# A change to a kernel

A Trainium2 kernel in Tile. Each change is traced through the code before it is run; then its result is given, and at the end why.

## The inputs

From the reference program:

~~~python
D_MODEL = 1024
BATCH = 1
SEQ = 256
DEPTH = 2
GRID_W = 64
CTX_LEN = 256
NORM_EPS = 1e-6
N_MOD = 6
D_RNN = 1024
LRU_HEADS = 16
LRU_BW = D_RNN // LRU_HEADS
LRU_C = 8.0
CONV_W = 4
CONV_LEFT = 2
RET_HEADS = 8
RET_DK = 64
RET_DV = 128
RET_CHUNK = 128
ATT_HEADS = 16
ATT_KV_HEADS = 4
ATT_HD = 64
ATT_WIN = 128
ATT_BLOCK = 128
ROPE_BASE = 10000.0
N_GROUPS = 4
EXPERTS_PER_GROUP = 8
N_EXPERTS = N_GROUPS * EXPERTS_PER_GROUP
TOP_K = 2
D_EXPERT = 512
MOE_BLOCK = 128
N_BRANCHES = 3
IN_SPLITS = (D_RNN, D_RNN, RET_HEADS * RET_DK, RET_HEADS * RET_DK, RET_HEADS * RET_DV,
             RET_HEADS * RET_DV, ATT_HEADS * ATT_HD, ATT_KV_HEADS * ATT_HD, ATT_KV_HEADS * ATT_HD,
             N_BRANCHES * D_MODEL)
D_IN = sum(IN_SPLITS)
CTX_STATE_PARTS = (0, 3, 4, 7, 8)
kernel_name = 'hybrid_lru_retention_swa_hmoe_dit'
~~~

The reference program's inputs, by name, type and shape:

~~~text
x: float32 [1, 256, 1024]
c: float32 [1, 1024]
ctx: float32 [1, 256, 1024]
c_ctx: float32 [1024]
w_mod: float32 [2, 1024, 6144]
b_mod: float32 [2, 6144]
norm1_g: float32 [2, 1024]
norm2_g: float32 [2, 1024]
w_in: float32 [2, 1024, 9728]
lru_conv_w: float32 [2, 4, 1024]
lru_conv_b: float32 [2, 1024]
lru_wa: float32 [2, 2, 16, 64, 64]
lru_ba: float32 [2, 2, 1024]
lru_wx: float32 [2, 2, 16, 64, 64]
lru_bx: float32 [2, 2, 1024]
lru_lambda: float32 [2, 2, 1024]
ret_lambda: float32 [2, 2, 8]
attn_sink: float32 [2, 16]
w_branch_a: float32 [2, 1024, 1024]
w_branch_b: float32 [2, 1024, 1024]
w_branch_c: float32 [2, 1024, 1024]
w_out: float32 [2, 1024, 1024]
router_group_w: float32 [2, 1024, 4]
router_group_b: float32 [2, 4]
router_expert_w: float32 [2, 1024, 32]
router_expert_b: float32 [2, 32]
expert_w_gate: float32 [2, 32, 1024, 512]
expert_w_up: float32 [2, 32, 1024, 512]
expert_w_down: float32 [2, 32, 512, 1024]
final_norm_g: float32 [1024]
~~~

## The kernel

This version passes the check below. Parts that the changes do not touch are left out, as marked.

~~~python
import collections
import math
from contextlib import ExitStack
import numpy as np
import concourse.bass as bass
import concourse.tile as tile
from concourse import mybir
from concourse._compat import with_exitstack
F32 = mybir.dt.float32
F32R = mybir.dt.float32r
I32 = mybir.dt.int32
AF = mybir.ActivationFunctionType
ALU = mybir.AluOpType
AX = mybir.AxisListType
P = 128
D = 1024
KT = D // P
SEG = 256
# ... lines 19 to 23 left out
NE = 32
DE = 512
CAP = 64
# ... lines 27 to 30 left out
def _const_table():
    f32 = np.float32
    cols, at = [], {}
    def put(name, a):
        a = np.asarray(a, f32).reshape(P, -1)
        at[name] = (sum(c.shape[1] for c in cols), a.shape[1])
# ... lines 37 to 66 left out
    put("io", np.broadcast_to(np.arange(1, CAP + 1)[None, :], (P, CAP)))
    put("ip", (p % CAP + 1)[:, None])
    return np.ascontiguousarray(np.concatenate(cols, axis=1)), at
@with_exitstack
def body(ctx: ExitStack, tc: tile.TileContext, A, cst, at, out):
    nc = tc.nc
    sb = ctx.enter_context(tc.tile_pool(name="sb", bufs=1))
    psp = ctx.enter_context(tc.tile_pool(name="psp", bufs=8, space=bass.MemoryType.PSUM))
    BUFS = {"uT": 4, "yhl": 4, "y32": 2, "mg": 2, "raw": 2, "ws": 6, "dc": 1, "t4": 7, "t2": 11, "da": 1}
    SIZE = {"uT": 2048, "yhl": 2048, "y32": 2048, "mg": 2048, "raw": 2048, "ws": 1024, "dc": 2048, "t4": 1024,
            "t2": 512, "da": 640}
    cnt = [0]
    def T(tag, shape, dt=F32, name=None):
        cnt[0] += 1
        n = int(np.prod(shape[1:]))
        if tag in BUFS:
            assert n <= SIZE[tag], (tag, shape)
            return sb.tile(list(shape), dt, tag=tag, bufs=BUFS[tag], name=f"{name or tag}_{cnt[0]}",
                           padded_shape=[P, *shape[1:]] if shape[0] != P else None)
        return sb.tile(list(shape), dt, tag=tag, name=f"{name or tag}_{cnt[0]}")
    def S(shape, dt=F32, name="sm", bufs=2):
        cnt[0] += 1
        return sb.tile(list(shape), dt, tag=name, bufs=bufs, name=f"{name}_{cnt[0]}")
    def PS(shape, name="ps"):
        cnt[0] += 1
        return psp.tile(list(shape), F32, tag="ps", bufs=8, name=f"{name}_{cnt[0]}")
# ... lines 93 to 123 left out
    hd = tc.dram_tile([SEG, D], F32, name="h_dram")
    hx = tc.dram_tile([2 * SEG, D], F32, name="h_mid_dram")
    def src_rows(L, t):
        if L == 0:
            return A["ctx"][0, t * P:(t + 1) * P] if t < 2 else A["x"][0, (t - 2) * P:(t - 1) * P]
        return hd[(t - 2) * P:(t - 1) * P]
    class Dense:
        def __init__(self, seq):
            self.seq, self.at, self.raws, self.parts, self.held = seq, 0, {}, {}, 0
        def halves(self, i, kh):
            self.load(i)
            raw = self.raws[i][:, 4 * kh:4 * kh + 4]
            hi = T("ws", [P, 4, 256], F32R, name="whi")
            lo = T("ws", [P, 4, 256], F32R, name="wlo")
# ... lines 138 to 144 left out
        def load(self, upto):
            for i in range(len(self.raws), min(upto + 1, len(self.seq))):
                w2d, c0 = self.seq[i]
                self.raws[i] = T("raw", [P, 8, 256])
                nc.sync.dma_start(self.raws[i], w2d[:, c0:c0 + 256].rearrange("(k p) n -> p k n", p=P))
# ... lines 150 to 153 left out
        def ahead(self):
            self.load(self.at + 1)
            self.split(self.at)
        def step(self):
# ... lines 158 to 160 left out
            self.load(i + 2)
            self.split(i + 1)
            return self.parts[i]
        def T(self, x, n0, n1):
            xhi, xlo = x
            his, los = self.step()
            ps = [PS([P, n1 - n0], "pT") for _ in range(2)]
            for kh in range(2):
                for j in range(2):
                    for k in range(4):
                        kk = 4 * kh + k
                        wh, wl = his[kh][:, k, j * P:(j + 1) * P], los[kh][:, k, j * P:(j + 1) * P]
                        pe.matmul(ps[j], wh, xhi(kk)[:, n0:n1], start=kk == 0, stop=False)
                        pe.matmul(ps[j], wh, xlo(kk)[:, n0:n1], start=False, stop=False)
                        pe.matmul(ps[j], wl, xhi(kk)[:, n0:n1], start=False, stop=kk == 7)
                    tick()
            return ps
        def first(self, x):
            xhi, xlo = x
            self.load(1)
            ps = [[PS([P, 512], "pT") for _ in range(2)] for _ in range(2)]
            for kh in range(2):
# ... lines 183 to 185 left out
                for c in range(2):
                    hi = T("ws", [P, 4, 256], F32R, name="whi")
                    lo = T("ws", [P, 4, 256], F32R, name="wlo")
# ... lines 189 to 191 left out
                if kh:
                    self.at = 2
                    self.parts = {0: None, 1: None}
                    self.load(3)
# ... lines 196 to 208 left out
        def N(self, x, t0, t1):
# ... lines 210 to 212 left out
            for b in range(t0 // 2, t1 // 2):
# ... lines 214 to 225 left out
    def dense_list(L):
        w, seq = A["w_in"][L], []
# ... lines 228 to 232 left out
        def br(x, nm):
            return [s for dc in range(4) for s in ((w, C_GATE + D * x + 256 * dc), (A[nm][L], 256 * dc))]
# ... lines 235 to 239 left out
        return seq + [(A["w_out"][L], 256 * n) for n in range(4)]
# ... lines 241 to 244 left out
    nc.sync.dma_start(craw[:, 0], A["c"].rearrange("b (p k) -> p (b k)", k=8))
    nc.sync.dma_start(craw[:, 1], A["c_ctx"].rearrange("(p k) -> p k", k=8))
# ... lines 247 to 250 left out
    hs = {}
    for t in range(4):
        hs[t] = T("t4", [P, D], name="h0")
        nc.sync.dma_start(hs[t], src_rows(0, t))
    def load_mod0(i, half, kq, tag):
        w = T(tag, [P, 4, 512], name="wmod")
        nc.sync.dma_start(w, A["w_mod"][0, :, i * D + 512 * half:i * D + 512 * half + 512]
                          .rearrange("(p k) n -> p k n", k=8)[:, 4 * kq:4 * kq + 4])
        return w
    def load_mod(L, i, kq, tag):
        w = T(tag, [P, 2, D], name="wmod")
        nc.sync.dma_start(w, A["w_mod"][L, :, i * D:(i + 1) * D]
                          .rearrange("(p k) n -> p k n", k=8)[:, 2 * kq:2 * kq + 2])
        return w
    def load_bias(L, i):
        bt = T("t2", [P, SEG], name="bmod")
        pool.memset(bt, 0.0)
        for m in range(2):
            src = A["b_mod"][L, i * D:(i + 1) * D]
# ... lines 270 to 276 left out
    rows, lam_all = [T("t2", [96, P], name="rows") for _ in range(DEPTH)], T("t2", [P, 64], name="lam")
    sinkb = sb.tile([P, 32], F32, tag="sinkb", name="sinkb")
    def load_small(n):
        if n == 2:
            for dst, nm in ((lam_all[:, 32:64], "ret_lambda"), (sinkb, "attn_sink")):
                nc.sync.dma_start(dst, bass.AP(tensor=A[nm].tensor, offset=A[nm].offset, ap=[[0, P], [1, 32]]))
            return
        L = 0 if n < 2 else 1
        for o, nr, nm in (((0, 8, "norm1_g"), (8, 32, "lru_conv_w"), (40, 8, "lru_conv_b")) if n == 0 else
# ... lines 286 to 288 left out
            src = A[nm][L] if len(A[nm].shape) == 2 else A[nm][L].rearrange("j d -> (j d)")
            nc.sync.dma_start(rows[L][o:o + nr, :], src.rearrange("(r c) -> r c", c=P))
    for n, tag in enumerate(["yhl"] * 4 + ["y32"] * 2 + ["mg"] * 2):
        half, i, kq = n // 4, 1 - n // 2 % 2, n % 2
        wmod[i, half, kq] = load_mod0(i, half, kq, tag)
# ... lines 294 to 297 left out
        if n in (3, 5):
            dns[0].load(n // 2 - 1)
    vec = []
    def vectors(L):
        ps = PS([P, 96])
# ... lines 303 to 340 left out
    mod_d = [[tc.dram_tile([2, D], F32, name=f"modd{L}_{i}") for i in range(6)] for L in range(DEPTH)]
    modT = [[None] * 6 for _ in range(DEPTH)]
    def mod_vec(L, i):
        ps = PS([P, SEG], "psmod")
        bt = None
        for kh in range(2):
            ws = [load_mod(L, i, 2 * kh + n, "mg") for n in range(2)]
# ... lines 348 to 350 left out
            for k in range(4):
                for g in range(4):
                    tc.keep_in_program_order(
                        pe.matmul(ps[32 * g:32 * g + 32], sT[:, 4 * kh + k], ws[k // 2][:, k % 2, g * SEG:(g + 1) * SEG],
# ... lines 355 to 371 left out
    def mod_half(half):
        pss = [PS([P, P], "psmod") for _ in range(2)]
        for i in (1, 0):
            for kq in range(2):
                w = wmod.pop((i, half, kq))
                for k in range(4):
                    for g in range(4):
                        pe.matmul(pss[i][32 * g:32 * g + 32], sT[:, 4 * kq + k], w[:, k, g * P:(g + 1) * P],
                                  start=kq + k == 0, stop=kq == 1 and k == 3, tile_position=(0, 32 * g))
# ... lines 381 to 389 left out
    def bcast(dst, dram_row):
        nc.sync.dma_start(dst, bass.AP(tensor=dram_row.tensor, offset=dram_row.offset, ap=[[0, P], [1, D]]))
    soon, pend, fills, ticks, rate = collections.deque(), collections.deque(), [iter(())], [0], [1.0]
    def tick():
# ... lines 394 to 396 left out
        for _ in range(int(ticks[0] * rate[0]) - int((ticks[0] - 1) * rate[0])):
# ... lines 398 to 406 left out
    def staged(units, step):
# ... lines 408 to 411 left out
        return [[f for _, _, f in sorted(rows[n], key=lambda r: r[:2])] for n in range(min(rows), max(rows) + 1)]
# ... lines 413 to 418 left out
    def rope_T(ps, scale, n0, kind, name, then=None, dst=None):
        x = T("t2", [P, 512], name=name) if dst is None else dst
        act.activation(x[:, n0:], ps, AF.Copy, scale=scale)
        def rest():
            pr = PS([P, SEG], "prot")
            pe.matmul(pr, C("rot" + kind), x[:, SEG:], start=True, stop=True)
            tmp = T("t2", [P, SEG], name="rtmp")
            dve.tensor_mul(tmp, pr, C("sin" + kind))
            dve.tensor_mul(x[:, SEG:], x[:, SEG:], C("cos" + kind))
            dve.tensor_add(x[:, SEG:], x[:, SEG:], tmp)
# ... lines 429 to 432 left out
    def rms_scale(x, junk):
# ... lines 434 to 436 left out
        rsqrt(rs, ss, 1.0 / D, 1)
        return rs
    def norm1(L, hs):
        xs = {}
        xt = [T("uT", [P, 2, D], name="xn") for _ in range(2)]
        rs = {}
        xs = {t: xt[t // 2][:, t % 2] for t in range(4)}
        if L:
            s4, r4 = S([P, 4, 2], name="n1s", bufs=1), S([P, 4, 1], name="n1r", bufs=1)
            for n in range(2):
                cc = slice(512 * n, 512 * n + 512)
                for t in range(4):
                    act.activation(xs[t][:, cc], hs[t][:, cc], AF.Square, accum_out=s4[:, t, n:n + 1])
            for b in range(2):
                sl = slice(2 * b, 2 * b + 2)
                dve.tensor_reduce(r4[:, sl], s4[:, sl], axis=AX.X, op=ALU.add)
                rsqrt(r4[:, sl], r4[:, sl], 1.0 / D, 2)
            for t in range(4):
                tc.keep_in_program_order(dve.tensor_scalar(xs[t], hs[t], r4[:, t], None, op0=ALU.mult))
        for t in range(0 if L else 5):
            if t < 4:
                rs[t] = rms_scale(hs[t], xs[t])
            if t:
                if t % 2:
                    act.activation(xs[t - 1], hs[t - 1], AF.Copy, scale=rs[t - 1])
                else:
                    dve.tensor_scalar(xs[t - 1], hs[t - 1], rs[t - 1], None, op0=ALU.mult)
        hi, lo = [], []
        for _ in range(2):
            hi.append(T("uT", [P, 4, 512], F32R, name="uhi"))
            lo.append(T("uT", [P, 4, 512], F32R, name="ulo"))
        us, early = {}, modT[L][0] is None
        pss = [PS([P, 4, P], "psu") for _ in range(8)]
# ... lines 470 to 506 left out
    def load_lru_w(L, c):
# ... lines 508 to 512 left out
        for di in range(2):
            for ty, nm in enumerate(("lru_wa", "lru_wx")):
                for par in range(2):
                    nc.sync.dma_start(
                        wb[64 * par:64 * par + 64, :, 2 * di + ty, 64 * par:64 * par + 64],
                        A[nm][L, di, 4 * c + par:4 * c + 4:2].rearrange("k i j -> i k j"))
    def lru(L, dn, u, q0, between):
        vt = vec[L]
        y = [T("y32", [P, 4, 512], name="ya") for _ in range(2)]
# ... lines 522 to 525 left out
    def lru_block(L, dn, x, q0, vt, y, c):
        px, py = dn.first(x) if dn.at == 0 and q0 == 0 else (dn.T(x, 0, 512), None)
# ... lines 528 to 563 left out
        py = py or dn.T(x, q0, 512)
# ... lines 565 to 577 left out
        def scan(kk):
            Tt, Q, G = st["T"], st["Q"], st["G"]
            k, hs = 2 * c + kk, []
            for di in range(2):
# ... lines 582 to 592 left out
                hs.append(h)
            dve.tensor_add(hs[0][:, q0:], hs[0][:, q0:], hs[1][:, q0:])
            dve.scalar_tensor_tensor(y[k // 4][:, k % 4, q0:], hs[0][:, q0:], 0.25, ges[kk], op0=ALU.mult, op1=ALU.mult)
# ... lines 596 to 601 left out
    def retention(L, dn, x, q0):
        t0 = q0 // P
        s0 = q0 // SEG
        nt = 4 - t0
        z, mf, mb = C("z"), C("mf"), C("mb")
        st, H = {}, [{} for _ in range(8)]
# ... lines 608 to 641 left out
        def value(h, ts):
# ... lines 643 to 645 left out
            for t in ts:
                ops = [(d["sA"][:, jt, (t - t0) * P:(t - t0 + 1) * P], jt) for jt in range(2)]
# ... lines 648 to 651 left out
        def norm(h):
# ... lines 653 to 656 left out
            for t in range(t0, 4):
                dve.bn_stats(st6[:, t], py[:, t])
                dve.bn_aggr(mv[:, t], st6[:, t])
            rsqrt(rs[:, t0:], mv[:, t0:, 1:2], 1.0, nt)
            sgh = d["sg"][:, :, hh * P:(hh + 1) * P]
            yc = T("t2", [P, 4, P], name="ryc")
            dve.tensor_sub(yc[:, t0:], py[:, t0:], mv[:, t0:, 0:1].to_broadcast([P, nt, P]))
            dve.tensor_mul(sgh, sgh, rs[:, t0:].to_broadcast([P, nt, P]))
            dve.tensor_mul(sgh, sgh, yc[:, t0:])
        def put(h):
            d, hh = H[h], h % 2
            if "y" not in st:
                st["y"] = [T("y32", [P, 4, 512], name="yb") for _ in range(2)]
            pt = PS([P, 4, P], "pryT")
            for t in range(t0, 4):
                pe.transpose(pt[:, t], d["sg"][:, t - t0, hh * P:(hh + 1) * P], ident)
            act.activation(st["y"][h // 4][:, h % 4, q0:], pt[:, t0:].rearrange("p t n -> p (t n)"), AF.Copy, scale=0.5)
# ... lines 674 to 679 left out
        def keys(c):
            pk = dn.T(x, 0, 512)
            kt = T("t4", [P, 2, 512], name="rk2") if L else [T("t2", [P, 512], name="rk") for _ in range(2)]
# ... lines 683 to 692 left out
        def gates(pr):
            sg = T("t2", [P, 2, 256], name="rg") if L else T("t4", [P, 4, 256], name="rg")
            for b, ps in enumerate(dn.N(x, t0, 4)):
# ... lines 696 to 714 left out
    def attention(L, dn, x, q0):
        t0 = q0 // P
        pk = dn.T(x, 0, 512)
        ks, ys, Q = [], {}, [None] * 4
        def stack(kr, i):
# ... lines 720 to 722 left out
            else:
                kk = [T("t4", [P, 2, 512], F32R, name="ak2") for _ in range(2)]
# ... lines 725 to 734 left out
        for b, ps in enumerate(dn.N(x, 0, 4)):
# ... lines 736 to 783 left out
        def put(G, g, s):
            if "y" not in ys:
                ys["y"] = [T("y32", [P, 4, 512], name="yc") for _ in range(2)]
# ... lines 787 to 800 left out
        for g in range(4):
            for s in range(q0 // SEG, 2):
                G = {}
                for hg in range(4):
                    ds = [{} for _ in range(1 if s == 0 else 2)]
                    def val(G=G, ds=ds, g=g, hg=hg, s=s):
                        value(G, [[ds[0]["pT"][:, 2 * i + kt] for kt in range(2)] for i in range(2)] if s == 0
                              else [[d["pT"][:, kt] for kt in range(4)] for d in ds], g, hg)
                    for i, d in enumerate(ds):
                        more = []
                        if i == len(ds) - 1:
# ... lines 812 to 862 left out
    def out_proj(L, dn, mm, q0, ex):
        t0 = q0 // P
        m2 = T("mg", [P, 2, D], name="mod2")
        for m in range(2 if L == 0 else 1):
            bcast(m2[:, m], mod_d[L][2][m])
        a2 = T("mg", [P, 2, D], name="a2")
        g2 = T("t4", [P, D], name="g2")
        bcast(g2, A["norm2_g"][L])
# ... lines 871 to 873 left out
        hs, vs, ss = {}, {}, S([P, 4, 4], name="vss", bufs=1)
        for t in range(t0, 4):
            hs[t] = T("t4", [P, D], name="h")
            nc.sync.dma_start(hs[t], src_rows(L, t))
        if L == 0:
            v01 = T("uT", [P, 2, D], name="v01")
            vs = {t: v01[:, t] for t in range(2)}
        vs.update((t, T("t4", [P, D], name="v")) for t in (2, 3))
        for nch in range(4):
            ps = dn.N(mm, t0, 4)
            if nch < 2:
                ex.load((7 if nch else 3) if L else (5 if nch else 1))
            for b in range(t0 // 2, 2):
                for i in range(2):
                    t = 2 * b + i
                    tmp = T("t2", [P, 256], name="otmp")
                    cc = slice(256 * nch, 256 * nch + 256)
                    dve.scalar_tensor_tensor(tmp, ps[b - t0 // 2][:, i], 0.5, m2[:, 1 - b, cc], op0=ALU.mult, op1=ALU.mult)
                    dve.tensor_add(hs[t][:, cc], hs[t][:, cc], tmp)
                    q = slice(32 * nch, 32 * nch + 32)
                    dve.tensor_mul(by_block(vs[t])[:, q], hs[t][:, cc].rearrange("p (q k) -> p q k", k=8),
                                   a2[:, 1 - b, cc].rearrange("p (q k) -> p q k", k=8))
                    act.activation(tmp, hs[t][:, cc], AF.Square, accum_out=ss[:, t, nch:nch + 1])
        return hs, vs, ss
    def onehot(R, qd, NTL):
        OH = T("ws", [P, NTL, 4, CAP], F32R, name="OH")
        dve.tensor_tensor(OH, C("io")[:, None, None, :].to_broadcast([P, NTL, 4, CAP]),
                          R[:, :, 4 * qd:4 * qd + 4].unsqueeze(3).to_broadcast([P, NTL, 4, CAP]), op=ALU.is_equal)
        return OH
    def norm2_router(L, vs, ss, q0, ex):
        t0 = q0 // P
        NTL = 4 - t0
        s2, s2n = T("raw", [P, 2, D], name="s2"), T("raw", [P, 2, D], name="s2n")
# ... lines 907 to 913 left out
        nc.sync.dma_start(wr[:, :, 0:4], A["router_group_w"][L].rearrange("(p k) n -> p k n", p=P))
        nc.sync.dma_start(wr[:, :, 4:36], A["router_expert_w"][L].rearrange("(p k) n -> p k n", p=P))
        br = S([P, 36], name="br", bufs=1)
        for o, n, nm in ((0, 4, "router_group_b"), (4, 32, "router_expert_b")):
            s = A[nm][L]
            nc.sync.dma_start(br[:, o:o + n], bass.AP(tensor=s.tensor, offset=s.offset, ap=[[0, P], [1, n]]))
        ex.load(10 if L else 8)
        vh = [T("uT", [P, 2, D], F32R, name="vhi") for _ in range(NTL // 2)]
        vl = [T("uT", [P, 2, D], F32R, name="vlo") for _ in range(NTL // 2)]
        lg = T("t2", [P, NTL, 36], name="lg")
        def part(tl, eng):
            hi, lo, v = vh[tl // 2][:, tl % 2], vl[tl // 2][:, tl % 2], vs[t0 + tl]
# ... lines 926 to 928 left out
        for b in range(t0 // 2, 2):
            sl = slice(2 * b, 2 * b + 2)
            dve.tensor_reduce(rs[:, sl], ss[:, sl], axis=AX.X, op=ALU.add)
            rsqrt(rs[:, sl], rs[:, sl], 1.0 / D, 2)
# ... lines 933 to 935 left out
        for b in range(NTL // 2):
            vT = {}
            for tl in (2 * b, 2 * b + 1):
                for kh in range(2):
                    ps = PS([P, 4, P], "pvT")
                    for k in range(4):
                        kk = 4 * kh + k
                        pe.transpose(ps[:, k], vs[t0 + tl][:, kk * P:(kk + 1) * P], ident)
                    vT[tl, kh] = T("t2", [P, 4, P], name="vT")
                    (dve.tensor_copy if kh and t0 + tl > 1 else act.copy)(vT[tl, kh], ps)
            for tl in (2 * b, 2 * b + 1):
                for k in range(8):
                    pe.matmul(pl[:, tl], vT[tl, k // 4][:, k % 4], wr[:, k], start=k == 0, stop=k == 7)
        for tl in range(NTL - 2):
            part(tl, dve)
# ... lines 951 to 995 left out
        for tl in range(NTL):
            pe.transpose(pt[:, tl], R[:, tl], ident)
# ... lines 998 to 1023 left out
        dve.tensor_scalar(nb, ct, float(CAP), None, op0=ALU.is_gt)
        for m in range(2, NTL * P // CAP):
            dve.tensor_scalar(tm, ct, float(CAP * m), None, op0=ALU.is_gt)
# ... lines 1027 to 1031 left out
        dve.tensor_scalar(bs, bs, float(CAP), float(-CAP), op0=ALU.mult, op1=ALU.add)
        ov = t3(NE, "ov", 1)
        dve.tensor_scalar(ov, R, float(CAP), None, op0=ALU.is_gt)
# ... lines 1035 to 1044 left out
        ni = S([1, 1], I32, name="ni", bufs=1)
        dve.tensor_copy(ni, en[0:1, NE - 1:NE])
        return dict(OH=OH, vh=vh, vl=vl, R=R, RT=RT, W2=W2, V12=V12, w12=w12, en=en, ni=ni, NTL=NTL, t0=t0)
    class Experts:
        def __init__(self, L, slots):
            self.L, self.slots, self.tiles = L, slots, []
# ... lines 1051 to 1058 left out
            self.tags, ring = [], collections.deque(slots)
# ... lines 1060 to 1064 left out
        def load(self, n):
            for i in range(len(self.tiles), min(n, len(self.seq))):
                e, kind, kh = self.seq[i]
                src = A["expert_w_" + kind][self.L, e].rearrange("(p k) n -> p k n", p=P)
                tag, ks = self.tags[i], []
                nt = 2 if tag in ("ws", "t4") else 1
                per = src.shape[1] // 2 // nt
                for t in range(nt):
                    w = T(tag, [P, per, src.shape[2]], name="we")
                    k0 = per * (nt * kh + t)
                    nc.sync.dma_start(w, src[:, k0:k0 + per])
                    ks += [w[:, k] for k in range(per)]
                self.tiles.append(ks)
        def get(self, e0, kind):
            i = self.seq.index((e0, kind, 0))
            self.load(i + 4)
            return [self.tiles[i + g] + self.tiles[i + 2 + g] for g in range(2)]
    def swiglu(pg, pu, wsl, n):
        th = T("t2", [P, DE], name="mth")
        act.activation(th[:n], pg[:n], AF.Tanh, scale=0.5)
        dve.scalar_tensor_tensor(th[:n], th[:n], 1.0, pg[:n], op0=ALU.add, op1=ALU.mult)
        hh = T("t2", [P, DE], name="mh")
# ... lines 1087 to 1089 left out
    def moe(L, r, ex, hs):
        NTL, t0 = r["NTL"], r["t0"]
        vh, vl, R, RT, W2 = r["vh"], r["vl"], r["R"], r["RT"], r["W2"]
        acc, NP = [], NE // 2
        keep = tc.keep_in_program_order
        def mm(*a, **k):
            keep(pe.matmul(*a, **k))
        if L:
            m5 = [T("t4", [P, D], name="mod5") for _ in range(NTL // 2)]
            for m in range(NTL // 2):
                bcast(m5[m], mod_d[L][5][m])
        else:
            for t in range(4):
                nc.sync.dma_start(hx[t * P:(t + 1) * P], hs[t])
        ex.load(len(ex.slots))
        OHs, xTs, sels, sl, hTs, ys = {}, {}, {}, {}, {}, {}
        def select(p):
            sels[p] = T("t2", [NE, 2, CAP], F32R, name="sel")
            dve.tensor_copy(sels[p], ident[:NE, 2 * p:2 * p + 2].unsqueeze(2).to_broadcast([NE, 2, CAP]))
        def gather(qd, kh):
            if kh == 0:
                OHs[qd] = r["OH"] if qd == 0 else onehot(R, qd, NTL)
                xTs[qd] = []
            OHf = OHs[qd].rearrange("p t e s -> p t (e s)")
            xT = T("ws", [P, 4, 256], name="xT")
            xTs[qd].append(xT)
            for kp in (2 * kh, 2 * kh + 1):
                ps = PS([P, 2, 256], "pxT")
                for i in range(2):
                    k = 2 * kp + i
                    n = 0
                    for tl in range(NTL):
                        for vv in (vh, vl):
                            mm(ps[:, i], vv[tl // 2][:, tl % 2, k * P:(k + 1) * P], OHf[:, tl],
                                      start=n == 0, stop=n == 2 * NTL - 1)
                            n += 1
                (act.copy if kp % 2 else dve.tensor_copy)(xT[:, 2 * (kp % 2):2 * (kp % 2) + 2], ps)
        def slots(p):
            e0, pi, OHf = 2 * p, p % 2, OHs[p // 2].rearrange("p t e s -> p t (e s)")
            pw = PS([P, 2, 2], "pwsl")
            for tl in range(NTL):
                mm(pw.rearrange("p e i -> p (e i)"), OHf[:, tl, pi * P:(pi + 1) * P],
                          W2[:, tl, e0:e0 + 2].rearrange("p e i -> p (e i)"), start=tl == 0, stop=tl == NTL - 1)
            wsl = S([P, 1], name="wsl", bufs=2)
            for g in range(2):
                dve.tensor_reduce(wsl[64 * g:64 * g + 64], pw[64 * g:64 * g + 64, g], axis=AX.X, op=ALU.add)
            prb = PS([P, NTL * P], "prb")
            mm(prb, sels.pop(p).rearrange("e g s -> e (g s)"), RT.rearrange("e t n -> e (t n)"),
                      start=True, stop=True)
            OHT = T("t2", [P, NTL * P], F32R, name="OHT")
            dve.tensor_scalar(OHT, prb, C("ip"), None, op0=ALU.is_equal)
            sl[p] = wsl, OHT
        def into(p):
            xT, pgu = xTs[p // 2], []
            for kind in ("gate", "up"):
                wts = ex.get(2 * p, kind)
                ps = PS([P, DE], "p" + kind)
                for k in range(8):
                    if p == 0 and kind == "gate" and k == 4:
                        gather(0, 1)
                    for g in range(2):
                        o = p % 2 * P + 64 * g
                        mm(ps[64 * g:64 * g + 64], xT[k // 4][:, k % 4, o:o + 64],
                                  wts[g][k], start=k == 0, stop=k == 7, tile_position=(0, 64 * g))
                pgu.append(ps)
            if p == 0:
                slots(0)
            hTs[p] = swiglu(*pgu, sl[p][0], P)
        def flip(p):
            pt = PS([P, 4, P], "phT")
            for f in range(4):
                keep(pe.transpose(pt[:, f], hTs[p][:, f * P:(f + 1) * P], ident))
            hTs[p] = T("t2", [P, 4, P], name="hT")
            act.copy(hTs[p], pt)
        def down(p):
            wts, hT = ex.get(2 * p, "down"), hTs.pop(p)
            yh, yl = T("t4", [P, D], F32R, name="myh"), T("t4", [P, D], F32R, name="myl")
            ys[p] = yh, yl
            for half in range(2):
                cc = slice(512 * half, 512 * half + 512)
                pd = PS([P, 512], "pdn")
                for f in range(4):
                    for g in range(2):
# ... lines 1173 to 1182 stand in the diff
        def combine(p):
            (yh, yl), OHT = ys.pop(p), sl.pop(p)[1]
            last = p >= NP - 2 and not L
            if p == NP - 2 and not L:
                for tl in range(NTL):
                    a, h = acc[tl // 2][:, tl % 2], hs[t0 + tl]
                    dve.tensor_mul(a, a, m5[1 if t0 + tl < 2 else 0])
                    dve.tensor_add(h, h, a)
            if not acc and not L:
                acc.extend(T("mg", [P, 2, D], name="acc") for _ in range(NTL // 2))
            for half in range(2):
                cc = slice(512 * half, 512 * half + 512)
                for tl in range(NTL):
                    ps = PS([P, 512], "pcb")
                    mm(ps, OHT[:, tl * P:(tl + 1) * P], yh[:, cc], start=True, stop=False)
                    mm(ps, OHT[:, tl * P:(tl + 1) * P], yl[:, cc], start=False, stop=True)
                    if L:
                        h = hs[t0 + tl][:, cc]
                        dve.tensor_add(h, h, ps)
                        continue
                    dst = acc[tl // 2][:, tl % 2, cc]
                    if last:
                        h = hs[t0 + tl][:, cc]
                        dve.tensor_mul(dst, ps, m5[1 if t0 + tl < 2 else 0][:, cc])
                        (pool if tl < NTL // 2 else dve).tensor_add(h, h, dst)
                    elif p == 0:
                        dve.tensor_copy(dst, ps)
                    else:
# ... lines 1211 to 1218 stand in the diff
            if p == NP - 2 and L == 0:
                m5 = [T("ws", [P, D], name="mod5") for _ in range(NTL // 2)]
                for m in range(NTL // 2):
                    bcast(m5[m], mod_d[L][5][m])
                for t in range(4):
                    hs[t] = T("t4", [P, D], name="h")
# ... lines 1225 to 1258 stand in the diff
            e1 = S([P, 1], name="e1f", bufs=1)
            dve.tensor_reduce(e1, ef, axis=AX.X, op=ALU.add)
            ei = S([1, 1], I32, name="ei", bufs=1)
            dve.tensor_scalar(ei, e1[0:1], float(NE - 1), None, op0=ALU.min)
            ev = nc.sync.value_load(ei[0:1, 0:1], min_val=0, max_val=NE - 1)
            vb = S([P, NTL, 2], name="vb", bufs=1)
            dve.tensor_scalar(vb, V12, base, None, op0=ALU.subtract)
            oh = [T("t2", [P, NTL, CAP], name="xoh") for _ in range(2)]
            for i in range(2):
                dve.tensor_tensor(oh[i], C("io")[:, None, :].to_broadcast([P, NTL, CAP]),
                                  vb[:, :, i:i + 1].to_broadcast([P, NTL, CAP]), op=ALU.is_equal)
            pw = PS([CAP, 2], "xpw")
            for i in range(2):
                for tl in range(NTL):
                    pe.matmul(pw[:, 0:1], oh[i][:, tl], w12[:, tl, i:i + 1], start=i + tl == 0,
                              stop=i == 1 and tl == NTL - 1)
            wsl = S([CAP, 1], name="xwsl", bufs=1)
            dve.tensor_scalar(wsl, pw[:, 0:1], 0.5, None, op0=ALU.mult)
            dve.tensor_add(oh[0], oh[0], oh[1])
            ohr = T("t2", [P, NTL, CAP], F32R, name="xohr")
            dve.tensor_copy(ohr, oh[0])
            pt = PS([CAP, NTL, P], "xpt")
            for tl in range(NTL):
                pe.transpose(pt[:, tl], oh[0][:, tl], ident)
            OHT = T("t2", [CAP, NTL, P], F32R, name="xOHT")
            dve.tensor_copy(OHT, pt)
            xT = T("t2", [P, 8, CAP], name="xxT")
            px = PS([P, 8, CAP], "xpx")
            for k in range(8):
                n = 0
                for tl in range(NTL):
                    for vv in (vh, vl):
                        pe.matmul(px[:, k], vv[tl // 2][:, tl % 2, k * P:(k + 1) * P], ohr[:, tl],
# ... lines 1292 to 1302 stand in the diff
                        pe.matmul(ps, xT[:, 2 * kq + k], w[:, k], start=kq + k == 0, stop=kq == 3 and k == 1)
                pgu[kind] = ps
            hh = swiglu(pgu["gate"], pgu["up"], wsl, CAP)
            pt = PS([P, 4, CAP], "xphT")
            for f in range(4):
# ... lines 1308 to 1324 stand in the diff
                    ps = PS([P, 512], "xpc")
                    pe.matmul(ps, OHT[:, tl], yh[:, cc], start=True, stop=False)
                    pe.matmul(ps, OHT[:, tl], yl[:, cc], start=False, stop=True)
                    dst = dsts[tl][:, cc]
                    dve.tensor_add(dst, dst, ps)
            dve.tensor_scalar(base, base, float(CAP), None, op0=ALU.add)
    def mod_steps():
        for L, i in [(0, 2), (0, 4), (0, 3), (0, 5)] + [(1, i) for i in range(6)]:
            yield from mod_vec(L, i)
    fills[0] = mod_steps()
    for L in range(DEPTH):
        q0 = 0 if L == 0 else SEG
        dn = dns[L]
        if L == 0:
            load_lru_w(0, 0)
        u = norm1(L, hs)
        if not L:
            load_mask()
        load_tables()
        early, late = retention(L, dn, u, q0)
        ya = lru(L, dn, u, q0, early)
        ya, steps = split_y(ya, q0)
        push(steps[:3])
        yb = late(steps[3:])
        for _ in fills[0]:
            pass
        mg = [T("mg", [P, 4, 512], name="mg") for _ in range(2)]
        for dc in range(4):
            product(0, dc, dn, ya, gate(dn, u, q0), q0, mg)
        drain()
        yb, steps = split_y(yb["y"], q0)
        push(steps)
        yc, query = attention(L, dn, u, q0)
        rate[0] = 1.15 if L == 0 else 0.9
        query(0)
        query(1)
        for dc in range(4):
            product(1, dc, dn, yb, gate(dn, u, q0), q0, mg)
            if dc < 2:
                query(dc + 2)
        rate[0] = 1.0
        drain()
        yc, steps = split_y(yc["y"], q0)
        push(steps)
        mm, steps = split_y(mg, q0, ("y32", "uT"))
        for dc in range(4):
            ths = gate(dn, u, q0)
            drain()
            product(2, dc, dn, yc, ths, q0, mg)
            if dc:
                push(steps[:2] if dc == 1 else steps[dc:dc + 1])
        drain()
        if L == 0:
            ex = Experts(L, ["dc"] + ["yhl"] * 4 + ["y32"] * 2 + ["ws*", "raw", "mg*", "mg*", "raw", "t4+", "t4+"])
        else:
            ex = Experts(L, ["uT"] * 2 + ["dc"] + ["yhl"] * 4 + ["y32"] * 2 + ["ws*"] + ["raw"] * 2 + ["mg", "mg", "t4+"])
        hs, vs, ss = out_proj(L, dn, mm, q0, ex)
        r = norm2_router(L, vs, ss, q0, ex)
        fg = moe(L, r, ex, hs)
        if L == 0:
            for t in (2, 3):
                nc.sync.dma_start(src_rows(1, t), hs[t])
            dns[1].load(1)
    halves, fs = [slice(512 * n, 512 * n + 512) for n in range(2)], S([P, 2, 2], name="fss", bufs=1)
    for n, cc in enumerate(halves):
        for t in (2, 3):
            junk = T("t2", [P, 512], name="junk")
            act.activation(junk, hs[t][:, cc], AF.Square, accum_out=fs[:, t - 2, n:n + 1])
    for t in (2, 3):
        rs, rt = S([P, 1], name="ss", bufs=4), S([P, 1], name="rs", bufs=4)
        dve.tensor_reduce(rs, fs[:, t - 2], axis=AX.X, op=ALU.add)
        rsqrt(rt, rs, 1.0 / D, 1)
        for cc in halves:
            dve.scalar_tensor_tensor(hs[t][:, cc], hs[t][:, cc], rt, fg[:, cc], op0=ALU.mult, op1=ALU.mult)
            nc.sync.dma_start(out[0, (t - 2) * P:(t - 1) * P, cc], hs[t][:, cc])
_INS = ['x', 'c', 'ctx', 'c_ctx', 'w_mod', 'b_mod', 'norm1_g', 'norm2_g', 'w_in', 'lru_conv_w', 'lru_conv_b',
        'lru_wa', 'lru_ba', 'lru_wx', 'lru_bx', 'lru_lambda', 'ret_lambda', 'attn_sink', 'w_branch_a',
        'w_branch_b', 'w_branch_c', 'w_out', 'router_group_w', 'router_group_b', 'router_expert_w',
        'router_expert_b', 'expert_w_gate', 'expert_w_up', 'expert_w_down', 'final_norm_g']
def kernel(**inputs):
# ... lines 1405 to 1415 left out
    table, at = _const_table()
    arrays["in_const_dram"] = table
    cst = nc.dram_tensor("in_const_dram", table.shape, _mybir.dt.from_np(table.dtype), kind="ExternalInput").ap()
    out = nc.dram_tensor("out_0_dram", (1, SEG, D), F32, kind="ExternalOutput").ap()
# ... lines 1420 to 1423 left out
~~~

## The check

Each version is built for the chip and then run in the instruction-level simulator with its race detector on. The run must end, and the outputs must be finite and agree with the reference within bounds. A version can fail by a data race, a semaphore race, a deadlock, NaN or inf, wrong values, a read of memory that it has not written, or a refusal by the build. The simulator fills memory that was never written with NaN and refuses most reads of bytes that still belong to an earlier tile. Tile gives a tile its slot at its first write; tiles of one tag take their slots in the order in which the code first writes them, while other ready work may be reordered; a deadlock over slots is found when the kernel is built. The race detector takes semaphore waits and drains, with what follows from them, as order. Queue order serves between TensorE's matmuls and transposes, except in the row-tile case below; on another engine it does not order a compute instruction's write after an earlier compute instruction's read, whatever the distance. It also counts as data races, when nothing orders them, two engines on one PSUM bank and 32-partition quadrant, reads included; two matmuls from different row tiles of one tiling mode into one bank and quadrant; and two Pool instructions in which different Q7 cores both read or both write the same 16 partitions, the cores being counted from each operand's start partition. A wait on an engine's compute instruction covers its earlier compute instructions. Most reads of SBUF or PSUM bytes last written under another tensor's name are refused, padding included.

## Change 1, to the kernel above

~~~diff
--- before.py
+++ after.py
@@ -1173,10 +1173,10 @@
                         mm(pd[64 * g:64 * g + 64], hT[:, f, 64 * g:64 * g + 64], wts[g][f][:, cc],
                                   start=f == 0, stop=f == 3, tile_position=(0, 64 * g))
                 rows_out(yh[:, cc], yl[:, cc], pd, cc, P)
-        def rows_out(yh, yl, pd, cc, n):
+        def rows_out(yh, yl, pd, cc, n, tmp=None):
             y = pd
             if L:
-                y = T("t2", [n, 512], name="my")
+                y = T("t2", [n, 512], name="my") if tmp is None else tmp
                 dve.tensor_mul(y, pd, m5[0][:n, cc])
             act.copy(yh, y)
             dve.tensor_sub(yl, y, yh.bitcast(F32))
@@ -1211,8 +1211,10 @@
                         dve.tensor_add(dst, dst, ps)
         gather(0, 0)
         select(0)
-        fg = None
+        fg = nblk = None
         for p in range(NP):
+            if p == NP // 2 - 2:
+                nblk = nc.values_load(r["ni"][0:1, 0:1], min_val=0, max_val=NTL * P * 2 // CAP)
             if p == NP - 1 and L:
                 fg = T("t4", [P, D], name="fg")
                 bcast(fg, A["final_norm_g"])
@@ -1225,34 +1227,31 @@
                     nc.sync.dma_start(hs[t], hx[t * P:(t + 1) * P])
             if p == NP // 2:
                 down(p - 1)
+                ex.load(12 * p + sum(t[-1] != "*" for t in ex.slots))
                 combine(p - 1)
-                ex.load(12 * p + 4)
-                moe_rest(L, r, [hs[t0 + tl] if L else acc[tl // 2][:, tl % 2] for tl in range(NTL)], rows_out)
-                gather(p // 2, 0)
                 gather(p // 2, 1)
-                select(p)
-                slots(p)
-            if p + 1 < NP and p + 1 != NP // 2:
+                moe_rest(L, r, nblk, [hs[t0 + tl] if L else acc[tl // 2][:, tl % 2] for tl in range(NTL)], rows_out)
+            if p + 1 < NP:
                 select(p + 1)
             into(p)
             if p % (NP // 2):
                 down(p - 1)
             flip(p)
-            if p + 1 < NP and p + 1 != NP // 2:
+            if p + 1 < NP:
                 if p % 2:
                     gather((p + 1) // 2, 0)
-                    gather((p + 1) // 2, 1)
+                    if p + 1 != NP // 2:
+                        gather((p + 1) // 2, 1)
                 slots(p + 1)
             if p % (NP // 2):
                 combine(p - 1)
         down(NP - 1)
         combine(NP - 1)
         return fg
-    def moe_rest(L, r, dsts, rows_out):
+    def moe_rest(L, r, nblk, dsts, rows_out):
         NTL, vh, vl, V12, w12 = r["NTL"], r["vh"], r["vl"], r["V12"], r["w12"]
         base = S([P, 1], name="base", bufs=1)
         dve.memset(base, 0.0)
-        nblk = nc.values_load(r["ni"][0:1, 0:1], min_val=0, max_val=NTL * P * 2 // CAP)
         with tc.For_i(0, nblk, 1):
             ef = S([P, NE], name="ef", bufs=1)
             dve.tensor_scalar(ef, r["en"], float(CAP), base, op0=ALU.mult, op1=ALU.is_le)
@@ -1292,11 +1291,11 @@
                                   start=n == 0, stop=n == 2 * NTL - 1)
                         n += 1
             dve.tensor_copy(xT, px)
-            pgu = {}
+            pgu, ws = {}, [T("ws", [P, 2, DE], name="xw") for _ in range(2)]
             for kind in ("gate", "up"):
                 ps = PS([CAP, DE], "xp" + kind)
                 for kq in range(4):
-                    w = T("ws", [P, 2, DE], name="xw")
+                    w = ws[kq % 2]
                     nc.sync.dma_start(w, A["expert_w_" + kind][L, bass.ds(ev, 1)]
                                       .rearrange("a (p k) n -> p (a k) n", p=P)[:, 2 * kq:2 * kq + 2])
                     for k in range(2):
@@ -1308,17 +1307,17 @@
                 pe.transpose(pt[:, f], hh[:CAP, f * P:(f + 1) * P], ident[:CAP, :CAP])
             hT = T("t2", [P, 4, CAP], name="xhT")
             act.copy(hT, pt)
-            wd = [T("ws", [P, D], name="xwd") for _ in range(4)]
-            for f in range(4):
-                nc.sync.dma_start(wd[f], A["expert_w_down"][L, bass.ds(ev, 1)]
-                                  .rearrange("a (p k) n -> p (a k) n", p=P)[:, f])
             yh, yl = T("t4", [CAP, D], F32R, name="xyh"), T("t4", [CAP, D], F32R, name="xyl")
             for half in range(2):
                 cc = slice(512 * half, 512 * half + 512)
                 ps = PS([CAP, 512], "xpd")
-                for f in range(4):
-                    pe.matmul(ps, hT[:, f], wd[f][:, cc], start=f == 0, stop=f == 3)
-                rows_out(yh[:, cc], yl[:, cc], ps, cc, CAP)
+                for fh in range(2):
+                    wd = ws[fh]
+                    nc.sync.dma_start(wd, A["expert_w_down"][L, bass.ds(ev, 1)]
+                                      .rearrange("a (p k) n -> p (a k) n", p=P)[:, 2 * fh:2 * fh + 2, cc])
+                    for f in (2 * fh, 2 * fh + 1):
+                        pe.matmul(ps, hT[:, f], wd[:, f % 2], start=f == 0, stop=f == 3)
+                rows_out(yh[:, cc], yl[:, cc], ps, cc, CAP, xT.rearrange("p k c -> p (k c)")[:CAP])
             for tl in range(NTL):
                 for half in range(2):
                     cc = slice(512 * half, 512 * half + 512)
~~~

### Trace

1. The hunks, in order.
- `rows_out` gains `tmp`; for L=1 it replaces the "t2" tile `my`.
- `nblk` is loaded from `r["ni"]` at p = 6, in the pair loop.
- At p = 8: a larger `ex.load` before `combine(7)`, only `gather(4, 1)` before `moe_rest`; `select(8)`, `gather(4, 0)` and `slots(8)` move to p = 7. Tags "ws", "t2", `wsl`, "ps" and the expert slots.
- `moe_rest` takes `nblk`.
- Gate and up weights go through two "ws" tiles `ws[kq % 2]` of [128, 2, 512].
- Down weights reuse those two tiles per half; `tmp` is a view of `xT`.

2. `nblk`. `ni` is written by `dve.tensor_copy(ni, en[0:1, NE - 1:NE])` in `norm2_router`, before `moe`. NP = 16, so the load is at p = 6 and `tc.For_i(0, nblk, 1)` at p = 8. The bound is unchanged: 16 for L=0, 8 for L=1. The value exists before its use.

3. Order of the dictionaries. At p = 7: `select(8)`, `into(7)`, `down(6)`, `flip(7)`, `gather(4, 0)`, `slots(8)`, `combine(6)`. `slots(8)` reads `OHs[4]`, made by `gather(4, 0)` at `kh == 0`, and pops `sels[8]`. At p = 8: `down(7)`, `combine(7)`, `gather(4, 1)`, the loop, `select(9)`, `into(8)`. `into(8)` reads `xTs[4][0]` and `[1]`, both written, and `sl[8]`. At p = 9 and later odd p both gathers run as before; at p = 15 none. Every key is present.

4. `wsl` has two slots. `wsl` of pair 8 takes the slot of pair 6, last read in `into(6)`. Pair 8's tile crosses the loop, which uses the separate tag `xwsl`. Pair 9's takes pair 7's slot, read in `into(7)`. No cycle.

5. How many "ws" slots exist at the loop? `BUFS["ws"]` is 6. Across the loop live `OHs[4]` (read again by `slots(9)`) and the two `xT` of quad 4: three. The body holds `ws[0]` and `ws[1]`: five. Before the loop, `gather(4, 0)` needs two slots while `OHs[3]` (last read in `slots(7)`) and `xTs[3]` (last read in `into(7)`) drain; those readers are earlier in program order. One slot is left over, so the count closes unless prefetched expert weights sit in "ws".

6. The prefetch. Each pair uses 12 entries (2 experts, 3 kinds, 2 halves), so 12·8 = 96 are consumed by `down(7)`. L=0 slots: 14, of which "ws*", "mg*", "mg*" end in a star, so 11; `ex.load(107)`. L=1: 15 slots, one starred, 14; `ex.load(110)`. The lines that build `self.tags` are left out. The only "ws" entry is starred and is excluded from the count, but which tags entries 96 to 109 receive is not printed. An entry in "ws" would take two tiles (`nt = 2`), giving 3 + 2 + 2 = 7 against 6.

7. "t4" has 7 slots; the body needs `xyh` and `xyl`. L=0: `hs` went to `hx` and comes back at p = 14, so "t4" holds `myh`/`myl` of pair 7 (released by `combine(7)`) and at most two "t4+" entries of two tiles each: 4 + 2 = 6. L=1: `hs[2]`, `hs[3]`, one `m5`: three. One prefetched "t4+" entry adds two, the body two: 7, exactly the limit, with pair 7's tiles released by `combine(7)`, which precedes the loop. Does a prefetch DMA block `combine(7)`? A load waiting for a "t4" slot waits on `combine(7)`, which needs only "ps" tiles and no later DMA, so it resolves. With L=0 `acc` holds both "mg" slots; those entries are the starred ones.

8. "t2" has 11 slots. New across the loop: `OHT` of pair 8, one slot. `sels[8]` is read in `slots(8)`, `hTs[7]` in `down(7)`, `OHT` of pair 7 in `combine(7)`. The body allocates `oh` ×2, `ohr`, `xOHT`, `xxT`, `mth`, `mh`, `xhT`: eight. `my` added two for L=1 and is now gone from the body. Router tiles (`R`, `RT`, `W2`, `V12`, `w12`, `en`) are allocated in left-out lines. For L=0 the demand is at most 8 + 1 plus those; even without reuse, two slots remain, and `oh` is dead before `mth` is written.

9. Gate/up through two tiles. Gate kq=0 loads `ws[0]` with k 0..1, kq=1 `ws[1]` with k 2..3, kq=2 rewrites `ws[0]` with k 4..5, kq=3 `ws[1]` with k 6..7; up repeats this. Each DMA is traced after the matmuls `pe.matmul(ps, xT[:, 2 * kq + k], w[:, k], ...)` that read the earlier contents, on the same tile, and Tile tracks write-after-read on a tile and emits the wait on the TensorE instruction. The Trainium skill, "DMA: Bandwidth & Descriptors", warns that two DMAs on one queue are not ordered; here the order runs DMA completion, matmul, matmul completion, next DMA, so it does not rest on the queue. Every read follows a full write of the tile.

10. Down weights. The source view is [128, 4, 1024]; `[:, 2*fh:2*fh+2, cc]` is [128, 2, 512], equal to the tile's shape, with contiguous runs of 2048 bytes. fh=0: f = 0, 1 read `wd[:, 0]`, `wd[:, 1]` = k 0, 1; fh=1: f = 2, 3 read k 2, 3 from `ws[1]`. This is the pairing of the old `wd[f][:, cc]`. `start=f == 0`, `stop=f == 3` bracket four matmuls in one [64, 512] fp32 bank; no other matmul targets that tile. Half 1 reloads both tiles with columns 512..1023. The DMA is fp32 to fp32 on SP, no cast.

11. `tmp`. `xT` is [128, 8, 64] fp32; the view is [128, 512], cut to [64, 512] from partition 0, matching `pd` and `m5[0][:64, cc]`. One input is in PSUM, one in SBUF, so it is legal. The last reader of `xT` as data is the up matmul at kq=3, and `pd` depends on it through `swiglu`. In half 0 VectorE writes `y`, ScalarE reads it, VectorE reads it with `yh`; both SBUF inputs start at partition 0. Half 1's `tensor_mul` overwrites `y` after those reads: a write after read on one tile, which Tile gives a wait. The next trip's `dve.tensor_copy(xT, px)` rewrites all 128 partitions before any read. The bytes stay under one name. For L=0 `tmp` is unused.

12. Removed: four `xwd` tiles, six `xw` allocations and two `my`; their slot waits are replaced by the tile dependences of steps 9 to 11. PSUM: `pw` and `prb` of `slots(8)` and the gather banks are all evacuated before the loop. No pool grows.

13. No fault follows from the printed lines. The riskiest new access is the DMA that rewrites `ws[0]` while a group is open, closed by `w = ws[kq % 2]` keeping it on a tracked tile. The remaining exposure is a slot deadlock at the loop: "t4" at 7 of 7 for L=1, held down by `sum(t[-1] != "*" for t in ex.slots)` and `combine(p - 1)` before the loop, with the tag mapping unprinted. The version is expected to pass.

Verdict before the run: it passes the check (chance of passing: 66 in 100).

### Result

The version passed the check. It also gave the right result on a Trainium2 chip.

## Why change 1 passed

A near version deadlocked:

~~~text
DeadlockException: Deadlock detected!
Tile xoh_3478_18418 (needed by I-18389, BassTileLoopBlock from kernel.py::1255) is waiting for a slot of tag 't2' of pool 'sb' (bufs=11); only 2 of that tag's slots are held (by OHT_3436_18266, RT_3139_17055), but this control-flow block can't start until as many are free as its body uses.
Tile we_3518_18630 (needed by I-18631, InstDMACopy from kernel.py::1075) is waiting for a slot of tag 'mg' of pool 'sb' (bufs=2); all of that tag's slots are held by we_3451_18320, we_3452_18322.
[cut]
~~~

From that version to this one:

~~~diff
--- before.py
+++ after.py
@@ -1174,8 +1174,8 @@
                                   start=f == 0, stop=f == 3, tile_position=(0, 64 * g))
                 rows_out(yh[:, cc], yl[:, cc], pd, cc, P)
-        def rows_out(yh, yl, pd, cc, n):
+        def rows_out(yh, yl, pd, cc, n, tmp=None):
             y = pd
             if L:
-                y = T("t2", [n, 512], name="my")
+                y = T("t2", [n, 512], name="my") if tmp is None else tmp
                 dve.tensor_mul(y, pd, m5[0][:n, cc])
             act.copy(yh, y)
@@ -1318,5 +1318,5 @@
                     for f in (2 * fh, 2 * fh + 1):
                         pe.matmul(ps, hT[:, f], wd[:, f % 2], start=f == 0, stop=f == 3)
-                rows_out(yh[:, cc], yl[:, cc], ps, cc, CAP)
+                rows_out(yh[:, cc], yl[:, cc], ps, cc, CAP, xT.rearrange("p k c -> p (k c)")[:CAP])
             for tl in range(NTL):
                 for half in range(2):
~~~

The near version ran short of tag "t2" at the entry of `tc.For_i(0, nblk, 1)` for L=1. The deciding rule comes from the message, not from a skill page: the block "can't start until as many are free as its body uses".

`BUFS["t2"]` is 11. The message names two holders across the loop, `OHT_3436` and `RT_3139`, so 9 slots are free. The printed body allocates `xoh` twice, `xohr`, `xOHT`, `xxT`, `mth`, `mh` and `xhT`: 8. In the near version `rows_out` adds one `my` per half under `if L:`, which makes 10 against 9, and `xoh` never gets its slot.

Here `y = T("t2", [n, 512], name="my") if tmp is None else tmp` takes the view of `xT`, so the body uses 8 of the 9. The reuse is sound: `xT` is last read by the up matmuls, on which `pd` depends, and `dve.tensor_copy(xT, px)` rewrites it whole on the next trip.

The kernel before the change also had both `my` tiles. There `slots(p)` for pair 8 came after `moe_rest`, so likely only `RT` was held: 1 + 10 = 11.

The "mg" line is likely a consequence: both slots hold `we` tiles, which points to L=1, and their readers come after the blocked loop.

The trace in hindsight. Step 8 decided it, counting eight body tiles and noting that `my` was gone, though without the loop-entry rule. Its "two slots remain" leaves the router tiles uncounted, and the message shows one of them, `RT`, in "t2": 8 + `OHT` + `RT` = 10 of 11, one spare (shown for L=1, likely for L=0). Its appeal to `oh` dying early likely gives no relief at loop entry. Step 13 ranked the `ws[0]` rewrite and "t4" first and missed "t2", where the near version deadlocked. Steps 5 to 8 rested on left-out lines: the `self.tags` mapping and the router tiles' tags. The successful build settles the "ws" and "t4" doubts.

To carry over. When a change leaves more tiles live across a `For_i` block, add per tag the tiles held at entry and every tile the body allocates, helpers and conditional branches included, and compare the sum with `bufs`. A body count above `bufs` likely counts as `bufs`, since its tiles then share slots: the kernel before the change passed with twelve "ws" tiles in its loop body (eight `xw`, four `xwd`) against 6 slots. Up to that limit, do not count on early release inside the body.
